# A change to a kernel

A Trainium2 kernel in raw Bass. Each change is traced through the code before it is run; then its result is given, and at the end why.

## The inputs

From the reference program:

~~~python
D_MODEL = 1024
BATCH = 1
SEQ = 512
DEPTH = 1
HEAD_DIM = 64
MIX_WIDTH = D_MODEL
NSA_WIDTH = MIX_WIDTH // 2
DSA_WIDTH = MIX_WIDTH - NSA_WIDTH
NSA_HEADS = NSA_WIDTH // HEAD_DIM
NSA_KV_HEADS = 2
NSA_KV_W = NSA_KV_HEADS * HEAD_DIM
DSA_HEADS = DSA_WIDTH // HEAD_DIM
DSA_KV_HEADS = 2
DSA_KV_W = DSA_KV_HEADS * HEAD_DIM
IDX_HEADS = 4
IDX_DIM = 64
CMP_BLOCK = 32
CMP_STRIDE = 16
CMP_HIDDEN = 256
SEL_BLOCK = 64
SEL_TOPN = 16
WINDOW = 512
DSA_TOPK_MAX = 256
ROPE_THETA = 10000.0
EPS = 1e-6
Q_BLOCK = 128
SEL_Q_BLOCK = 64
NEG = -1e30
FORCE = 1e6
ATTN_SCALE = HEAD_DIM ** -0.5
IN_WIDTHS = (NSA_WIDTH, NSA_KV_W, NSA_KV_W, NSA_KV_W, NSA_KV_W, NSA_KV_W, NSA_KV_W,
             3 * NSA_HEADS, NSA_WIDTH,
             DSA_WIDTH, DSA_KV_W, DSA_KV_W, IDX_HEADS * IDX_DIM, IDX_DIM, IDX_HEADS, DSA_WIDTH)
IN_COLS = sum(IN_WIDTHS)
DEPTH_2 = 2
LRU_WIDTH = D_MODEL
LRU_BLOCKS = 8
LRU_BLOCK_W = LRU_WIDTH // LRU_BLOCKS
CONV_W = 4
LRU_C = 8.0
MLA_HEADS = 8
def setup_inputs(seed=0):
    out = dict(first_inputs(seed))
    for name, value in second_inputs(seed + 1).items():
        if name != "x":
            out[name + "_2"] = value
    return out
def setup_inputs(seed=0):
    import zlib
    import numpy as np
    out = dict(_drawn_inputs(seed))
    spreads = {}
    factors = {'norm_gain': 8.0,
     'nsa_q_gain': 8.0,
     'nsa_kc_gain': 31.504,
     'nsa_ks_gain': 8.0,
     'nsa_kw_gain': 8.0,
     'cmp_pe_k': 8.0,
     'cmp_k_b1': 29.639,
     'cmp_pe_v': 12.041,
     'cmp_v_b1': 64.0,
     'dsa_q_gain': 8.0,
     'dsa_k_gain': 8.0,
     'conv_b_2': 200.0,
     'lru_ba_2': 200.0,
     'lru_bx_2': 200.0,
     'q_norm_g_2': 64.0,
     'kv_norm_g_2': 64.0,
     'final_norm_g_2': 143.72,
     'b_ada_2': 7.228,
     'conv_w_2': 7.153,
     'lru_wa_2': 64.0,
     'lru_wx_2': 22.332,
     'lru_a_param_2': 64.0,
     'w_ffn_in_2': 8.0,
     'w_ffn_out_2': 8.0}
    for name, (base, spread) in spreads.items():
        noise = np.random.default_rng([zlib.crc32(name.encode()), seed]).standard_normal(out[name].shape)
        drawn = base * np.exp(spread * noise) if base else spread * noise
        out[name] = __import__('jax').numpy.asarray(drawn.astype(out[name].dtype))
    for name, factor in factors.items():
        out[name] = (out[name] * factor).astype(out[name].dtype)
    return out
~~~

## The kernel

This version passes the check below. Parts that the changes do not touch are left out, as marked.

~~~python
import math
from contextlib import ExitStack
import numpy as np
import concourse.bass as bass
from concourse import mybir
ALU = mybir.AluOpType
ACT = mybir.ActivationFunctionType
F32 = mybir.dt.float32
F32R = mybir.dt.float32r
BF16 = mybir.dt.bfloat16
I32 = mybir.dt.int32
AX_X = mybir.AxisListType.X
P = 128
D = 1024
KD = D // P
S = 512
NT = S // P
HEADS = 8
DH = 64
# ... lines 20 to 28 left out
LAYERS = 2
# ... lines 30 to 34 left out
RAW_RING = 7
SPLIT_RING = 4
ADA = 48
def stream_order():
    order = []
    ada = [("ada", 0, i) for i in range(ADA)]
    for g in P1_ORDER:
        for s in range(4):
            order.append(("p1", g, s))
            if g in (1, 4):
                order.append(ada.pop(0))
        if g in (2, 3):
            order += [("cw", g - 2, s) for s in range(4)]
# ... lines 48 to 55 stand in the diff
            order += [("xl", layer, 2 * q), ("xl", layer, 2 * q + 1), ("ga", layer, q), ("lg", layer, q)]
        order += [("ga", layer, n) for n in range(4, KD)]
        order += [("gb", layer, n) for n in range(KD)]
        order += [("kvq", layer, s) for s in range(4)]
        order += [("uv", layer), ("uqr", layer)]
        order += [("hd", layer, n) for n in range(4)]
        order += [("o2", layer, n) for n in range(KD)]
        for half in range(2):
            for f in range(half * FH, half * FH + FH):
                for kind in ("fg", "fu"):
                    order.append((kind, layer, f))
                    if ada:
                        order.append(ada.pop(0))
            for s in range(FH):
                order.append(("fo", layer, half, s))
                if ada:
# ... lines 72 to 78 stand in the diff
WEIGHTS = [key for key in STREAM if key[0] not in ("ada", "cw")]
WSLOT = {key: n for n, key in enumerate(WEIGHTS)}
# ... lines 81 to 86 stand in the diff
    anchors = [("p1", g, 3) for g in P1_ORDER] + [("o1", n) for n in range(KD)]
    for half in range(2):
        anchors += [("fu", 0, f) for f in range(half * FH, half * FH + FH)]
        anchors += [fo_slot(0, half, n) for n in range(KD)]
    anchors = list(dict.fromkeys(anchors))
    out = {}
    for layer in range(LAYERS):
# ... lines 94 to 100 stand in the diff
    return out
MODS = mod_points()
# ... lines 103 to 109 stand in the diff
    "p_norm", "hid_lo", "w_used",
# ... lines 111 to 117 stand in the diff
    return "read_dve" if v % 4 == 3 else "read_act"
UNITS2 = [(h, qt) for h in range(HEADS) for qt in range(NT)]
def program(nc, a, known):
    note = {}
    with ExitStack() as ctx:
# ... lines 123 to 142 left out
        vec1 = small("vec1", [P, 3 * KD], F32)
        par = small("par", [P, LAYERS, PCOLS], F32)
        mod = small("mod", [P, LAYERS, ADA], F32)
# ... lines 146 to 156 left out
        rsum = small("rsum", [P, 8], F32)
        coef = small("coef", [P, 8], F32)
        gate = small("gate", [P, NT, 28], F32)
        kst = small("kst", [P, 3, NT * 8], F32)
        W0 = (cur[0] + 63) // 64 * 64
        def w(name, shape, dt, kb):
            return at(name, shape, dt, W0 + kb * KB)
# ... lines 164 to 179 left out
        TAB = w("TAB", [P, 2, NT, DH], F32, 69.25)
        CS1 = w("CS1", [P, 2, NT, HALF], F32, 71.25)
# ... lines 182 to 187 stand in the diff
        pe2 = w("pe2", [P, 2, 16], F32, 91)
        cscmp = w("cscmp", [P, 2, HALF], F32, 91.125)
# ... lines 190 to 192 left out
        MIX = w("MIX", [P, NT, D], F32, 8)
        PT1 = w("PT1", [P, RING, S], F32, 52)
# ... lines 195 to 215 left out
        PT2 = w("PT2", [P, 2, NT, S], F32, 72)
# ... lines 217 to 219 left out
        CQH = at("CQH", [P, 2, S], F32R, 25 * KB)
        CKH = at("CKH", [P, S], F32R, 29 * KB)
# ... lines 222 to 232 left out
        landed = [ctx.enter_context(nc.semaphore(f"slot_landed{i}")) for i in range(RAW_RING)]
        sem = {name: ctx.enter_context(nc.semaphore(name)) for name in SEMAPHORES}
        step = sem["step"]
        count = dict.fromkeys(SEMAPHORES, 0)
        def mark(name, *key, by=1):
            count[name] += by
            note[(name,) + key] = count[name]
            return by
        def value(*key):
            if known and key not in known:
                raise KeyError(key)
            return known.get(key, 1)
        def own():
            count["step"] += 1
            return count["step"]
        def ring(key):
            return SLOT[key] % RAW_RING
        def loads(key):
            return 16 * (SLOT[key] // RAW_RING + 1)
# ... lines 252 to 254 left out
        def raw(key):
            return RAW[SLOT[key] % RAW_RING]
# ... lines 257 to 260 left out
        def bank_of(*key):
            return bank[known.get(("bank",) + key, 0)]
# ... lines 263 to 266 left out
        def _(sp):
            def load(dst, src):
                sp.dma_start(dst, src).then_inc(sem["consts"], mark("consts", by=16))
# ... lines 270 to 272 left out
            for s in range(4):
                sp.dma_start(RAW[s][:], a["stream"][s]).then_inc(landed[s], 16)
# ... lines 275 to 291 left out
            for s in range(4, RAW_RING):
                sp.dma_start(RAW[s][:], a["stream"][s]).then_inc(landed[s], 16)
            with sp.Fori(1, len(STREAM) // RAW_RING) as i:
                for s in range(RAW_RING):
                    sp.wait_ge(sem["passed"], i * RAW_RING + (s + 1 - RAW_RING))
                    sp.dma_start(RAW[s][:], a["stream"][bass.ds(i * RAW_RING + s, 1)].rearrange(
                        "o p c -> (o p) c")).then_inc(landed[s], 16)
            for k in range(KD):
                sp.wait_ge(sem["normed"], value("normed", "fin", k))
                sp.dma_start(a["out"][:, k, :], YA[:, k, :]).then_inc(sem["stored"], mark("stored", k, by=16))
            sp.wait_ge(sem["stored"], 16 * KD)
        @block.gpsimd
        def _(pool):
            at_slot = [0]
            def pass_through(key, ahead=SPLIT_RING - 1):
                pass_to(SLOT[WEIGHTS[min(WSLOT[key] + ahead, len(WEIGHTS) - 1)]] + 1)
# ... lines 308 to 314 stand in the diff
                    else:
                        pool.wait_ge(sem["w_hi"], value("w_hi", *k))
                        nc.gpsimd.tensor_tensor(lo(k)[:], raw(k)[:], hi(k)[:].bitcast(F32),
                                                ALU.subtract).then_inc(sem["passed"], mark("passed", *k))
                        at_slot[0] += 1
                        continue
                    pool.wait_ge(sem["passed"], max(1, count["passed"]))
# ... lines 322 to 327 stand in the diff
                        pass_through(key_of(k))
                    pool.wait_ge(sem["square"], value("square", tag, k))
                    if k > 1:
                        pool.wait_ge(sem["sq_added"], value("sq_added", tag, k - 1))
                    nc.gpsimd.tensor_tensor(total[:], sq[:, 0, :] if k == 1 else total[:],
                                            sq[:, k % 2, :], ALU.add).then_inc(
                        sem["sq_added"], mark("sq_added", tag, k))
            nc.gpsimd.memset(VBLK[:], 0.0).then_inc(sem["pool_set"], mark("pool_set", 0))
            nc.gpsimd.memset(KC2[:], 0.0).then_inc(sem["pool_set"], mark("pool_set", 1))
            pool.wait_ge(sem["consts"], value("consts", "all"))
            for kv in range(2):
                pass_through(("p1", (4, 2)[kv], 3))
                pool.wait_ge(sem["read_act"], value("read_act", "tc", kv))
                if kv:
                    pool.wait_ge(sem["full"], value("full", "hid", 0))
# ... lines 343 to 347 left out
            pass_through(("p1", 6, 3), 0)
            pool.wait_ge(sem["full"], value("full", "p1", 6, NT - 1))
# ... lines 350 to 358 stand in the diff
                    sem["gmix"], mark("gmix", qt))
            add_squares("m0", SQT, SQ2, lambda k: ("o1", k))
            for layer in range(LAYERS):
                pass_through(("kvq", layer, 3))
                pool.wait_ge(sem["ya_gated"], value("ya_gated", layer, KD - 1))
                pool.wait_ge(sem["passed"], max(1, count["passed"]))
                nc.gpsimd.memset(KPE[DH:P, 0, :], 0.0)
                nc.gpsimd.memset(KPE[0:DH, 1, :], 0.0).then_inc(sem["pool_set"], mark("pool_set", "kpe", layer))
                pool.wait_ge(sem["pool_set"], value("pool_set", "kpe", layer))
# ... lines 368 to 371 left out
        def _(act):
            split_next = [0]
            def split_through(key, ahead=SPLIT_RING - 1):
                last = min(WSLOT[key] + ahead, len(WEIGHTS) - 1)
                while split_next[0] <= last:
                    k = WEIGHTS[split_next[0]]
                    act.wait_ge(landed[ring(k)], loads(k))
                    if split_next[0] >= SPLIT_RING:
                        act.wait_ge(*last_use(WEIGHTS[split_next[0] - SPLIT_RING]))
                    nc.scalar.activation(hi(k)[:], raw(k)[:], ACT.Copy).then_inc(sem["w_hi"], mark("w_hi", *k))
                    split_next[0] += 1
            def evict(dst, *key, func=ACT.Copy, **kw):
                act.wait_ge(sem["full"], value("full", *key))
                b = bank_of(*key)
                n = int(np.prod(dst.shape[1:]))
                return nc.scalar.activation(dst, b[0:dst.shape[0], 0:n], func, **kw).then_inc(
                    sem["read_act"], mark("read_act", *key))
            def square(tag, k, sq):
# ... lines 390 to 392 left out
                nc.scalar.activation(sq[:, k % 2, :], X[:, k, :], ACT.Square).then_inc(
                    sem["square"], mark("square", tag, k))
            def norm_hi(tag, tmp, shift):
                for k in range(KD):
                    act.wait_ge(sem["normed"], value("normed", tag, k))
# ... lines 398 to 408 left out
            act.wait_ge(sem["consts"], value("consts", "all"))
# ... lines 410 to 420 left out
                    act.wait_ge(sem["full"], value("full", "p1", g, tt))
# ... lines 422 to 426 left out
                            sem["read_act"], mark("read_act", "p1", g, tt))
# ... lines 428 to 439 left out
                act.wait_ge(sem["full"], value("full", "tc", kv))
                b = bank_of("tc", kv)
                act.wait_ge(sem["pool_set"], value("pool_set", 1))
# ... lines 443 to 447 left out
                last.then_inc(sem["read_act"], mark("read_act", "tc", kv))
# ... lines 449 to 466 left out
            act.wait_ge(sem["full"], value("full", "co", 1))
            b = bank_of("co", 1)
            act.wait_ge(sem["pool_set"], value("pool_set", 0))
# ... lines 470 to 473 left out
            last.then_inc(sem["read_act"], mark("read_act", "co", 1))
            evict_group(5)
            evict_group(6)
            for i in range(3):
                act.wait_ge(sem["full"], value("full", "tk", i))
                b = bank_of("tk", i)
                nc.scalar.activation(KT[0:DH, 2 * i, :], b[0:DH, :], ACT.Copy)
                nc.scalar.activation(KT[DH:P, 2 * i + 1, :], b[DH:P, :], ACT.Copy).then_inc(
                    sem["read_act"], mark("read_act", "tk", i))
            for i in range(4):
                evict(QNT[:, i, :], "tqn", i)
            act.wait_ge(sem["full"], value("full", "tkc"))
            b = bank_of("tkc")
            nc.scalar.activation(KCT[0:DH, :], b[0:DH, 0:NCMP], ACT.Copy)
            nc.scalar.activation(KCT[DH:P, :], b[0:DH, NCMP:2 * NCMP], ACT.Copy).then_inc(
                sem["read_act"], mark("read_act", "tkc"))
            act.wait_ge(step, value("angles"))
            nc.scalar.activation(cs2[:], cs2[:], ACT.Sin).then_inc(sem["cos_sin"], mark("cos_sin"))
            for qt in range(NT):
                act.wait_ge(sem["cmp_shift"], value("cmp_shift", qt))
                nc.scalar.activation(PC[:, qt % 2], PC[:, qt % 2], ACT.Exp).then_inc(
                    sem["cmp_exp"], mark("cmp_exp", qt))
# ... lines 496 to 504 stand in the diff
                    if u >= RING:
                        act.wait_ge(sem["full"], value("full", "t", 1, u - RING))
                    act.wait_ge(sem["full"], value("full", "s", 1, u))
                    b = bank_of("s", 1, u)
# ... lines 509 to 518 stand in the diff
                nc.scalar.activation(HH[:, i, :], b[:], ACT.Copy).then_inc(sem["mix_hi"], mark("mix_hi", i))
            for n in range(KD):
                split_through(("o1", n))
                act.wait_ge(sem["x_new"], value("x_new", "m0", n))
                square("m0", n, SQT)
            for layer in range(LAYERS):
# ... lines 525 to 529 left out
                for q in range(4):
                    split_through(("xl", L, 2 * q))
                    for n in (2 * q, 2 * q + 1):
# ... lines 533 to 535 left out
                            act.wait_ge(sem["full"], value("full", "li", L, n - 2))
                        nc.scalar.activation(XCH[:, n % 2, :], XC[:, n, :], ACT.Copy).then_inc(
# ... lines 538 to 541 left out
                    for n in (2 * q, 2 * q + 1):
                        evict(LR[:, n, :], "lr", L, n, func=ACT.Sigmoid, bias=vec(PBA + n))
                        evict(LI[:, n, :], "li", L, n, func=ACT.Sigmoid, bias=vec(PBX + n))
                        act.wait_ge(sem["read_act"], value("read_act", "lr", L, n))
                        nc.scalar.activation(YA[:, n, :], LR[:, n, :], ACT.Tanh, scale=csc[:, L, n:n + 1]).then_inc(
                            sem["tanh"], mark("tanh", L, n))
                for n in range(KD):
                    act.wait_ge(sem["tanh"], value("tanh", L, n))
                    nc.scalar.activation(LR[:, n, :], LR[:, n, :], ACT.Exp, scale=csc[:, L, n:n + 1]).then_inc(
# ... lines 551 to 554 left out
                for n in range(KD):
                    act.wait_ge(sem["one_aa"], value("one_aa", L, n))
                    nc.scalar.activation(YA[:, n, :], YA[:, n, :], ACT.Sqrt, scale=-1.0).then_inc(
                        sem["mult"], mark("mult", L, n))
# ... lines 559 to 563 left out
                act.wait_ge(sem["full"], value("full", "kvq", L, NT - 1))
                for tt in range(NT):
                    evict(KVR[:, tt, :], "kvq", L, tt)
                for i in range(3):
                    act.wait_ge(sem["full"], value("full", "tc2", L, i))
                    b = bank_of("tc2", L, i)
                    dst = CQH[:, i, :] if i < 2 else CKH[:]
                    nc.scalar.activation(dst, b[:], ACT.Identity, scale=vec(PQG + i)).then_inc(
                        sem["c_hi"], mark("c_hi", L, i))
                act.wait_ge(sem["full"], value("full", "tc2", L, 3))
                b = bank_of("tc2", L, 3)
                nc.scalar.activation(KPE[0:DH, 0, :], b[0:DH, :], ACT.Copy)
                nc.scalar.activation(KPE[DH:P, 1, :], b[0:DH, :], ACT.Copy).then_inc(
                    sem["read_act"], mark("read_act", "tc2", L, 3))
                split_through(("uv", L))
                for tt in range(NT):
                    for half in range(2):
                        evict(V2[:, tt, half * 512:(half + 1) * 512], "v", L, tt, half)
                for tt in range(NT):
                    evict(QRR[:, tt, :], "qr", L, tt, scale=float(QK) ** -0.5)
                split_through(("uqr", L))
                for h in range(2):
                    evict(QN[:, h, :], "qn", L, h, scale=float(QK) ** -0.5)
# ... lines 587 to 592 stand in the diff
                        act.wait_ge(sem["nmax"], value("nmax", 2 + L, u))
                        if u >= RING:
                            act.wait_ge(sem["full"], value("full", "t", 2 + L, u - RING))
                        act.wait_ge(sem["full"], value("full", "s", 2 + L, u))
                        b = bank_of("s", 2 + L, u)
                        nc.scalar.activation(P2[:, u % RING, 0:n], b[:, 0:n], ACT.Exp,
# ... lines 599 to 616 stand in the diff
                        nc.scalar.activation(YH[:, h, :], YT[:, h % 2, :], ACT.Copy).then_inc(
                            sem["y_hi"], mark("y_hi", L, h))
                    if u < len(UNITS2):
                        h, qt = UNITS2[u]
                        if qt == 1 and 1 <= h < HEADS - 1:
                            split_through(("hd", L, (h + 1) // 2))
                            act.wait_ge(sem["full"], value("full", "s", 2 + L, 4 * (h - 1) + 3))
# ... lines 624 to 629 left out
                for half in range(2):
                    for f in range(half * FH, half * FH + FH):
# ... lines 632 to 637 left out
                        nc.scalar.activation(HDH[:, f % FH, :], HF[:, f % 2, :], ACT.Copy).then_inc(
                            sem["hid_hi"], mark("hid_hi", L, f))
                    for n in range(KD):
                        split_through(fo_slot(L, half, n))
                        if half == 1:
                            tag = next_norm(L)
                            act.wait_ge(sem["x_new"], value("x_new", tag, n))
                            square(tag, n, SQT)
                        else:
                            act.wait_ge(sem["x_half"], value("x_half", L, n))
        @block.vector
# ... lines 649 to 655 stand in the diff
            def ada_one():
                k = ada_list[ada_next[0]]
                _, layer, i = k
                cb, r = divmod(i, 8)
                acc = ACC[:, cb % 2, :]
                c = vec1[:, 2 * KD + r:2 * KD + r + 1]
                dve.wait_ge(landed[ring(k)], loads(k))
                if r == 0:
                    if cb >= 2:
                        dve.wait_ge(sem["full"], value("full", "mod", layer, cb - 2))
                    elif layer:
                        dve.wait_ge(sem["full"], value("full", "mod", layer - 1, ADA // 8 - 2 + cb))
                    ins = V.tensor_scalar(acc, raw(k)[:], c, None, ALU.mult)
                else:
                    dve.wait_ge(sem["ada"], value("ada", layer, i - 1))
                    ins = V.scalar_tensor_tensor(out=acc, in0=raw(k)[:], scalar=c, in1=acc, op0=ALU.mult,
                                                 op1=ALU.add)
                ins.then_inc(sem["ada"], mark("ada", layer, i))
                ada_next[0] += 1
            def mods(key):
                for layer, cb in MODS.get(key, ()):
                    dve.wait_ge(sem["full"], value("full", "mod", layer, cb))
                    b = bank_of("mod", layer, cb)
                    V.tensor_tensor(mod[:, layer, 8 * cb:8 * cb + 8], b[:, 0:8],
                                    par[:, layer, PB_ADA + 8 * cb:PB_ADA + 8 * cb + 8], ALU.add).then_inc(
                        sem["read_dve"], mark("read_dve", "mod", layer, cb))
                    if cb in (1, 4):
                        dve.wait_ge(sem["read_dve"], value("read_dve", "mod", layer, cb))
# ... lines 684 to 702 left out
            def norm(tag, tmp, gain, shift):
                dve.wait_ge(sem["full"], value("full", "ss", tag))
                b = bank_of("ss", tag)
                V.tensor_scalar(stat[:, 0, :], b[:, 0:NT], 1.0 / D, EPS, ALU.mult, ALU.add).then_inc(
                    sem["read_dve"], mark("read_dve", "ss", tag))
                dve.wait_ge(sem["read_dve"], value("read_dve", "ss", tag))
                rsqrt(stat[:, 1, :], stat[:, 0, :], stat[:, 2, :])
                note[("rstd", tag)] = count["step"]
                dve.wait_ge(sem["full"], value("full", "rb", tag))
                b = bank_of("rb", tag)
                for k in range(KD + 1):
                    if k < KD:
                        dst = tmp(k)
# ... lines 716 to 719 left out
                        ins.then_inc(sem["normed"], mark("normed", tag, k))
# ... lines 721 to 756 left out
            def tmp4(i, x4, buf=None):
                _, A, B, _ = x4.shape
# ... lines 759 to 765 left out
            def head_rstd(x4, col, n):
# ... lines 767 to 769 left out
                _, A, B, _ = x4.shape
# ... lines 771 to 779 left out
                dve.wait_ge(sem["full"], value("full", "o", 2 + L, h))
# ... lines 781 to 790 left out
                dve.wait_ge(sem["square"], value("square", "n1", k))
                if k > 1:
                    dve.wait_ge(sem["n1_added"], value("n1_added", "n1", k - 1))
                V.tensor_tensor(SQS[:], RELU[:, 0, :] if k == 1 else SQS[:], RELU[:, k % 2, :], ALU.add).then_inc(
                    sem["n1_added"], mark("n1_added", "n1", k))
            dve.wait_ge(sem["consts"], value("consts", "all"))
# ... lines 797 to 831 left out
                dve.wait_ge(sem["read_act"], value("read_act", "p1", 0, t + 1))
# ... lines 833 to 875 left out
                        dve.wait_ge(sem["read_act"], value("read_act", "p1", 1, 3))
# ... lines 877 to 889 left out
                    dve.wait_ge(sem["read_act"], value("read_act", "p1", g, t))
# ... lines 891 to 899 left out
                dve.wait_ge(sem["full"], value("full", "idx", qt, 0))
                b = bank_of("idx", qt, 0)
                V.tensor_scalar(SCORE[:, 0:n], b[:, 0:n], 0.0, gate[:, qt, 24:25], ALU.max, ALU.mult).then_inc(
                    sem["read_dve"], mark("read_dve", "idx", qt, 0))
                dve.wait_ge(sem["read_dve"], value("read_dve", "idx", qt, 0))
                for h in range(1, 4):
                    dve.wait_ge(sem["read_act"], value("read_act", "idx", qt, h))
# ... lines 907 to 937 left out
            dve.wait_ge(sem["read_act"], value("read_act", "co", 0))
# ... lines 939 to 955 left out
            for i in range(4):
                dve.wait_ge(sem["full"], value("full", "tqd", i))
                b = bank_of("tqd", i)
                V.tensor_copy(QDT[:, i, :], b[:]).then_inc(sem["read_dve"], mark("read_dve", "tqd", i))
            for qt in range(NT + 2):
                if qt < NT:
                    pc = PC[:, qt % 2]
                    if qt >= 2:
                        dve.wait_ge(sem["full"], value("full", "ct", qt - 2))
                    for g in range(2):
                        dve.wait_ge(sem["full"], value("full", "cs", qt, g))
                        b = bank_of("cs", qt, g)
                        V.tensor_tensor(pc[:, 4 * g:4 * g + 4], b[:, 0:P].rearrange("p (h c) -> p h c", c=NCMP),
                                        spread(cmask[:, qt, :], "p (o c) -> p o c", [P, 4, NCMP]), ALU.add).then_inc(
                            sem["read_dve"], mark("read_dve", "cs", qt, g))
                    dve.wait_ge(sem["read_dve"], value("read_dve", "cs", qt, 1))
# ... lines 972 to 978 left out
                    V.reciprocal(CST[:, 2, :], CST[:, 1, :]).then_inc(step, 1)
# ... lines 980 to 988 left out
                if v >= 0:
                    dve.wait_ge(sem["full"], value("full", "cpv", v))
                    b = bank_of("cpv", v)
# ... lines 992 to 999 stand in the diff
                    dve.wait_ge(sem["full"], value("full", "s", 1, u))
                    b = bank_of("s", 1, u)
                    V.tensor_reduce(nmax[:, u % 8:u % 8 + 1], b[:, 0:n], AX_X, ALU.max, negate=True).then_inc(
                        sem["nmax"], mark("nmax", 1, u))
                v = u - T_LAG
                if 0 <= v < nU and evictor(v) == "read_dve":
                    n = (UNITS1[v][3] + 1) * P
                    dve.wait_ge(sem["full"], value("full", "t", 1, v))
                    b = bank_of("t", 1, v)
                    dve.wait_ge(sem["full"], value("full", *(("o", 1, v - RING) if v >= RING else ("cpv", 3))))
# ... lines 1010 to 1036 stand in the diff
                dve.wait_ge(sem["mix_hi"], value("mix_hi", i))
# ... lines 1038 to 1044 stand in the diff
                    sem["x_new"], mark("x_new", "m0", n))
                mods(("o1", n)) if n < KD - 1 else None
            ada_through(("xl", 0, 0))
            mods(("o1", KD - 1))
            for layer in range(LAYERS):
# ... lines 1050 to 1054 left out
                    dve.wait_ge(sem["full"], value("full", "xl", L, n))
# ... lines 1056 to 1081 left out
                        dve.wait_ge(sem["read_act"], value("read_act", "li", L, KD - 1))
# ... lines 1083 to 1085 left out
                    dve.wait_ge(sem["mult"], value("mult", L, n))
# ... lines 1087 to 1094 left out
                        dve.wait_ge(sem["read_act"], value("read_act", "ga", L, n))
                    V.tensor_tensor(YA[:, n, :], YA[:, n, :], SG[:, n, :], ALU.mult).then_inc(
                        sem["ya_gated"], mark("ya_gated", L, n))
                dve.wait_ge(sem["read_act"], value("read_act", "kvq", L, NT - 1))
# ... lines 1099 to 1127 left out
                    dve.wait_ge(sem["full"], value("full", "tc2", L, i))
# ... lines 1129 to 1133 left out
                        sem["read_dve"], mark("read_dve", "tc2", L, i))
                for t in range(NT):
                    dve.wait_ge(sem["read_act"], value("read_act", "qr", L, t))
# ... lines 1137 to 1140 left out
                    dve.wait_ge(sem["full"], value("full", "kn", L, h))
                    b = bank_of("kn", L, h)
                    V.tensor_copy(KN[:, h, :], b[:]).then_inc(sem["read_dve"], mark("read_dve", "kn", L, h))
                nU = len(UNITS2)
                for u in range(nU + O_LAG):
                    if u < nU:
                        n = (UNITS2[u][1] + 1) * P
                        dve.wait_ge(sem["full"], value("full", "s", 2 + L, u))
# ... lines 1149 to 1152 left out
                    if 0 <= v < nU:
                        n = (UNITS2[v][1] + 1) * P
                        cc = coef[:, v % 8:v % 8 + 1]
                        dve.wait_ge(sem["read_act"], value("read_act", "s", 2 + L, v))
# ... lines 1157 to 1165 left out
                            dve.wait_ge(sem["full"], value("full", "o", 2 + L, h - 2))
                        dve.wait_ge(sem["full"], value("full", "t", 2 + L, v))
# ... lines 1168 to 1170 left out
                            sem["read_dve"], mark("read_dve", "t", 2 + L, v))
# ... lines 1172 to 1176 left out
                            dve.wait_ge(sem["full"], value("full", "s", 2 + L, 4 * (h - 1) + 3))
                            dve.wait_ge(sem["full"], value("full", "kn", L, h + 1))
                            b = bank_of("kn", L, h + 1)
                            V.tensor_copy(KN[:, (h + 1) % 2, :], b[:]).then_inc(
                                sem["read_dve"], mark("read_dve", "kn", L, h + 1))
# ... lines 1182 to 1184 left out
                    dve.wait_ge(sem["full"], value("full", "o2", L, n))
# ... lines 1186 to 1193 left out
                        dve.wait_ge(sem["read_act"], value("read_act", "fg", L, f))
                        dve.wait_ge(sem["full"], value("full", "fu", L, f))
# ... lines 1196 to 1205 left out
                        dve.wait_ge(sem["full"], value("full", "fo", L, half, n))
# ... lines 1207 to 1218 left out
        def _(pe):
# ... lines 1220 to 1246 left out
                return ins.then_inc(sem["full"], mark("full", *key))
# ... lines 1248 to 1259 left out
                        pe.wait_ge(sem["passed"], value("passed", *slot))
# ... lines 1261 to 1274 left out
            def tokens(kind, slots, width, tag):
                b = [claim(*kind, tt) for tt in range(NT)]
                for s, slot in enumerate(slots):
                    pe.wait_ge(sem["passed"], value("passed", *slot))
# ... lines 1279 to 1299 left out
            def norm(tag, total):
                adder = "n1_added" if tag == "n1" else "sq_added"
                pe.wait_ge(sem[adder], value(adder, tag, KD - 1))
                pe.wait_ge(sem["consts"], value("consts", "all"))
# ... lines 1304 to 1312 left out
                                            stat[:, 1, tt:tt + 1].broadcast_to([P, P]), ident[:], start=True,
                                            stop=True)
# ... lines 1315 to 1321 stand in the diff
                                                start=True, stop=True)
                    full(last, "mod", layer, cb)
# ... lines 1324 to 1326 left out
            def index(qt):
                n = (qt + 1) * P
                for h in range(4):
                    pe.wait_ge(sem["read_act"], value("read_act", "ti", 2))
                    b = claim("idx", qt, h)
                    r = slice(DH * (h % 2), DH * (h % 2) + DH)
                    full(nc.tensor.matmul(b[:, 0:n], QIT[r, h // 2, qt * P:(qt + 1) * P], KIT[r, 0:n],
                                          start=True, stop=True), "idx", qt, h)
            def hidden(kv):
                pe.wait_ge(sem["ca"], value("ca", kv, 15))
                b = claim("hid", kv)
                for i in range(16):
                    slot = ("cw", kv, i // 4)
                    pe.wait_ge(landed[ring(slot)], loads(slot))
# ... lines 1341 to 1426 left out
            for u in range(nU + O_LAG):
                mods(("att", u))
                if u < nU:
                    br, j, g, qt = UNITS1[u]
# ... lines 1431 to 1449 left out
                if v >= 0:
                    br, j, g, qt = UNITS1[v]
# ... lines 1452 to 1598 left out
def lay_out(v):
    A = {k: np.asarray(x) for k, x in v.items()}
# ... lines 1601 to 1631 left out
    for L in range(LAYERS):
# ... lines 1633 to 1659 left out
        ada = A["w_ada_2"][L].reshape(KD, P, 6, 1024)
# ... lines 1661 to 1671 left out
    vec1 = np.concatenate([col(A["norm_gain"][0]), col(A["final_norm_g_2"]), col(A["c_2"][0])], 1)
# ... lines 1673 to 1708 left out
~~~

## The check

Each version is built for the chip and then run in the instruction-level simulator with its race detector on. The run must end, and the outputs must be finite and agree with the reference within bounds. A version can fail by a data race, a semaphore race, a deadlock, NaN or inf, wrong values, a read of memory that it has not written, or a refusal by the build. The simulator fills memory that was never written with NaN and refuses most reads of bytes that still belong to an earlier tile. The race detector takes semaphore waits and drains, with what follows from them, as order. Queue order serves between TensorE's matmuls and transposes, except in the row-tile case below; on another engine it does not order a compute instruction's write after an earlier compute instruction's read, whatever the distance. It also counts as data races, when nothing orders them, two engines on one PSUM bank and 32-partition quadrant, reads included; two matmuls from different row tiles of one tiling mode into one bank and quadrant; and two Pool instructions in which different Q7 cores both read or both write the same 16 partitions, the cores being counted from each operand's start partition. A wait on an engine's compute instruction covers its earlier compute instructions. Most reads of SBUF or PSUM bytes last written under another tensor's name are refused, padding included.

## Change 1, to the kernel above

~~~diff
--- before.py
+++ after.py
@@ -48,8 +48,7 @@
     order += [ada.pop(0) for _ in ATT_ADA]
     for n in range(KD):
         order.append(("o1", n))
-        if ada:
-            order += [ada.pop(0), ada.pop(0)]
+        order += [ada.pop(0) for _ in range((2, 3, 3, 3, 3, 2, 0, 0)[n])]
     for layer in range(LAYERS):
         ada = [("ada", layer + 1, i) for i in range(ADA)] if layer + 1 < LAYERS else []
         for q in range(4):
@@ -72,7 +71,7 @@
                     order.append(ada.pop(0))
         assert not ada
     return order
-ATT_ADA = tuple(range(2, 86, 3))
+ATT_ADA = tuple(range(2, 74, 3))
 P1_ORDER = (0, 1, 4, 2, 3, 5, 6)
 STREAM = stream_order()
 SLOT = {key: n for n, key in enumerate(STREAM)}
@@ -81,6 +80,8 @@
 assert len(STREAM) % RAW_RING == 0
 def fo_slot(layer, half, n):
     return ("fo", layer, half, (n * FH + FH - 1) // 8)
+def in_attention(key):
+    return key[:2] == ("ada", 0) and 8 <= key[2] < 8 + len(ATT_ADA)
 def next_norm(layer):
     return f"m{layer + 1}" if layer + 1 < LAYERS else "fin"
 def mod_points():
@@ -94,7 +95,7 @@
         for cb in range(ADA // 8):
             last = 8 * cb + 7
             if layer == 0 and 8 <= last < 8 + len(ATT_ADA):
-                key = ("att", ATT_ADA[last - 8] + 2)
+                key = ("att", ATT_ADA[last - 8] + 4)
             else:
                 key = next(k for k in anchors if SLOT[k] > SLOT[("ada", layer, last)] + 1)
             out.setdefault(key, []).append((layer, cb))
@@ -103,7 +104,7 @@
 PB_ADA, PCONV_W, PCONV_B, PBA, PBX, PA, PQG, PKVG, PCOLS = 0, 48, 80, 88, 96, 104, 112, 114, 115
 G_Q, G_KC, G_KS, G_KW, G_QD, G_KD, G_ONE, G_ROWS = 0, 1, 2, 3, 4, 5, 6, 7
 SEMAPHORES = (
-    "step", "consts", "x_in", "passed", "normed", "stored", "ada", "w_hi", "square", "sq_added", "n1_added", "x_in_2", "pool_set",
+    "step", "consts", "x_in", "passed", "normed", "stored", "ada", "w_hi", "square", "sq_added", "n1_added", "x_in_2", "ada_scaled", "ada_sum", "pool_set",
     "read_act", "full", "ca", "read_dve", "gmix", "h_hi", "lru_par", "lru_w", "topk", "iscore", "cos_sin",
     "cmp_shift", "cmp_exp", "nmax", "mix_hi", "x_new", "conv", "xc_hi", "tanh", "lru_a", "one_aa", "mult",
     "ya_gated", "c_hi", "y_full", "y_hi", "hid", "hid_hi", "x_half", "h_lo", "yb", "y_lo", "cmp_p", "xc_lo",
@@ -111,7 +112,7 @@
 )
 UNITS1 = [(b, j, g, qt) for b in (0, 1) for j in range(4) for qt in range(NT) for g in range(2)]
 UNITS1 += [(2, j, g, qt) for qt in range(NT) for j in range(4) for g in range(2)]
-O1_SPLITS = (85, 89, 93)
+O1_SPLITS = (75, 80, 88)
 T_LAG, O_LAG = 3, 4
 RING = 4
 def evictor(v):
@@ -182,6 +183,8 @@
         TMP = w("TMP", [P, 2, S], F32, 72.25)
         SQS = w("SQS", [P, S], F32, 76.25)
         ACC = w("ACC", [P, 2, 1024], F32, 78.25)
+        ADA_T = w("ADA_T", [P, 1024], F32, 72.25)
+        ADA_T2 = w("ADA_T2", [P, 1024], F32, 60)
         gains = w("gains", [P, G_ROWS, DH], F32, 86.25)
         cb1 = w("cb1", [P, 2, CMP_HID], F32, 88)
         cw2 = w("cw2", [P, 2, 2, DH], F32, 90)
@@ -308,7 +311,9 @@
             def pass_to(end):
                 while at_slot[0] < end:
                     k = STREAM[at_slot[0]]
-                    if k[0] == "ada":
+                    if in_attention(k):
+                        pool.wait_ge(sem["ada_scaled"], value("ada_scaled", k[2]))
+                    elif k[0] == "ada":
                         pool.wait_ge(sem["ada"], value("ada", *k[1:]))
                     elif k[0] == "cw":
                         pool.wait_ge(*last_use(k))
@@ -322,6 +327,14 @@
                     pool.sem_inc(sem["passed"], 1)
                     count["passed"] += 1
                     at_slot[0] += 1
+                    if in_attention(k) and k[2] % 8:
+                        add_ada(k[2])
+            def add_ada(i):
+                acc = ACC[:, i // 8 % 2, :]
+                if i % 8 > 1:
+                    pool.wait_ge(sem["ada_sum"], value("ada_sum", i - 1))
+                nc.gpsimd.tensor_tensor(acc, acc, (ADA_T, ADA_T2)[i % 2][:], ALU.add).then_inc(
+                    sem["ada_sum"], mark("ada_sum", i))
             def add_squares(tag, sq, total, key_of=None):
                 for k in range(1, KD):
                     if key_of:
@@ -350,9 +363,8 @@
             for i in range(3):
                 nc.gpsimd.memset(KT[DH:P, 2 * i, :], 0.0)
                 nc.gpsimd.memset(KT[0:DH, 2 * i + 1, :], 0.0).then_inc(sem["pool_set"], mark("pool_set", 2 + i))
+            pass_through(("o1", 0), 0)
             for qt in range(NT):
-                ready = UNITS1.index((2, 3, 1, qt)) + 3
-                pass_to(SLOT[("ada", 0, 8)] + sum(u < ready for u in ATT_ADA))
                 pool.wait_ge(sem["read_dve"], value("read_dve", "o", 1, UNITS1.index((2, 3, 1, qt))))
                 pool.wait_ge(sem["read_act"], value("read_act", "p1", 6, qt))
                 nc.gpsimd.tensor_tensor(MIX[:, qt, :], MIX[:, qt, :], Z[:, qt, :], ALU.mult).then_inc(
@@ -496,9 +508,29 @@
                 if qt >= 1:
                     evict(PT1[:, qt - 1, 0:256], "ct", qt - 1)
             evict(PT1[:, 3, 0:256], "ct", 3)
+            def scale_ada(i):
+                k = ("ada", 0, i)
+                cb, row = divmod(i, 8)
+                act.wait_ge(landed[ring(k)], loads(k))
+                if row == 0:
+                    dst = ACC[:, cb % 2, :]
+                    if cb == 1:
+                        act.wait_ge(step, value("setup"))
+                    else:
+                        act.wait_ge(sem["full"], value("full", "mod", 0, cb - 2))
+                else:
+                    dst = (ADA_T, ADA_T2)[i % 2][:]
+                    if i >= 11:
+                        act.wait_ge(sem["ada_sum"], value("ada_sum", i - 2 if row > 2 else i - row - 1))
+                nc.scalar.activation(dst, raw(k)[:], ACT.Identity, scale=vec1[:, 2 * KD + row:2 * KD + row + 1]).then_inc(
+                    sem["ada_scaled"], mark("ada_scaled", i))
             for u in range(len(UNITS1) + T_LAG):
                 if u in O1_SPLITS:
                     split_through(("o1", O1_SPLITS.index(u)), 0)
+                v = u - T_LAG
+                if v >= 0 and evictor(v) == "read_act":
+                    act.wait_ge(sem["full"], value("full", *(("o", 1, v - RING) if v >= RING else ("cpv", 3))))
+                    evict(PT1[:, v % RING, 0:(UNITS1[v][3] + 1) * P], "t", 1, v)
                 if u < len(UNITS1):
                     n = (UNITS1[u][3] + 1) * P
                     act.wait_ge(sem["nmax"], value("nmax", 1, u))
@@ -509,10 +541,8 @@
                     nc.scalar.activation(PR[:, u % RING, 0:n], b[:, 0:n], ACT.Exp, bias=nmax[:, u % 8:u % 8 + 1],
                                          accum_out=rsum[:, u % 8:u % 8 + 1]).then_inc(
                         sem["read_act"], mark("read_act", "s", 1, u))
-                v = u - T_LAG
-                if v >= 0 and evictor(v) == "read_act":
-                    act.wait_ge(sem["full"], value("full", *(("o", 1, v - RING) if v >= RING else ("cpv", 3))))
-                    evict(PT1[:, v % RING, 0:(UNITS1[v][3] + 1) * P], "t", 1, v)
+                if u in ATT_ADA:
+                    scale_ada(8 + ATT_ADA.index(u))
             for i in range(KD):
                 act.wait_ge(sem["full"], value("full", "tm", i))
                 b = bank_of("tm", i)
@@ -587,6 +617,18 @@
                 for i in range(4):
                     evict(QRT[:, i, :], "tq", L, i)
                 for u in range(len(UNITS2) + O_LAG):
+                    v = u - T_LAG
+                    if 0 <= v < len(UNITS2) and evictor(v) == "read_act":
+                        h, qt = UNITS2[v]
+                        if h >= 2:
+                            act.wait_ge(sem["full"], value("full", "o", 2 + L, h - 2))
+                        act.wait_ge(sem["full"], value("full", "t", 2 + L, v))
+                        b = bank_of("t", 2 + L, v)
+                        n = (qt + 1) * P
+                        nc.scalar.activation(
+                       PT2[:, h % 2, 0:qt + 1, qt * P:(qt + 1) * P],
+                       b[:, 0:n].rearrange("p (k q) -> p k q", k=qt + 1), ACT.Copy).then_inc(
+                            sem["read_act"], mark("read_act", "t", 2 + L, v))
                     if u < len(UNITS2):
                         h, qt = UNITS2[u]
                         n = (qt + 1) * P
@@ -599,18 +641,6 @@
                                              bias=nmax[:, u % 8:u % 8 + 1],
                                              accum_out=rsum[:, u % 8:u % 8 + 1]).then_inc(
                             sem["read_act"], mark("read_act", "s", 2 + L, u))
-                    v = u - T_LAG
-                    if 0 <= v < len(UNITS2) and evictor(v) == "read_act":
-                        h, qt = UNITS2[v]
-                        if h >= 2:
-                            act.wait_ge(sem["full"], value("full", "o", 2 + L, h - 2))
-                        act.wait_ge(sem["full"], value("full", "t", 2 + L, v))
-                        b = bank_of("t", 2 + L, v)
-                        n = (qt + 1) * P
-                        nc.scalar.activation(
-                       PT2[:, h % 2, 0:qt + 1, qt * P:(qt + 1) * P],
-                       b[:, 0:n].rearrange("p (k q) -> p k q", k=qt + 1), ACT.Copy).then_inc(
-                            sem["read_act"], mark("read_act", "t", 2 + L, v))
                     if u >= 7 and (u - 7) % 4 == 0:
                         h = (u - 7) // 4
                         act.wait_ge(sem["y_full"], value("y_full", L, h))
@@ -649,7 +679,7 @@
         def _(dve):
             V = nc.vector
             ada_next = [0]
-            ada_list = [k for k in STREAM if k[0] == "ada"]
+            ada_list = [k for k in STREAM if k[0] == "ada" and not in_attention(k)]
             def ada_through(key, behind=1):
                 while ada_next[0] < len(ada_list) and SLOT[ada_list[ada_next[0]]] <= SLOT[key] + behind:
                     ada_one()
@@ -992,8 +1022,6 @@
                     V.tensor_copy(MIX[:, v, 0:512], b[:]).then_inc(sem["read_dve"], mark("read_dve", "cpv", v))
             nU = len(UNITS1)
             for u in range(nU + O_LAG):
-                if u in ATT_ADA:
-                    ada_one()
                 mods(("att", u - 1))
                 if u < nU:
                     n = (UNITS1[u][3] + 1) * P
@@ -1010,27 +1038,31 @@
                     V.tensor_copy(PT1[:, v % RING, 0:n], b[:, 0:n]).then_inc(
                         sem["read_dve"], mark("read_dve", "t", 1, v))
                 v = u - O_LAG
-                if v >= 0:
-                    br, j, g, qt = UNITS1[v]
-                    head = 4 * g + j
-                    cc = coef[:, v % 8:v % 8 + 1]
+                if v >= 0 and v % 2:
+                    br, j, _, qt = UNITS1[v]
+                    cc = coef[:, (v - 1) % 8:v % 8 + 1]
                     dve.wait_ge(sem["read_act"], value("read_act", "s", 1, v))
-                    V.reciprocal(cc, rsum[:, v % 8:v % 8 + 1]).then_inc(step, 1)
-                    dve.wait_ge(step, own())
-                    dve.wait_ge(sem["full"], value("full", "o", 1, v))
-                    b = bank_of("o", 1, v)
+                    V.reciprocal(cc, rsum[:, (v - 1) % 8:v % 8 + 1]).then_inc(step, 1)
+                    dve.wait_ge(step, own())
                     if br < 2:
-                        V.tensor_tensor(cc, cc, gate[:, qt, 3 * head + 1 + br:3 * head + 2 + br], ALU.mult).then_inc(
-                            step, 1)
+                        c = 3 * j + 1 + br
+                        V.tensor_tensor(cc, cc, gate[:, qt, c:c + 13:12], ALU.mult).then_inc(step, 1)
                         dve.wait_ge(step, own())
-                        dst = MIX[:, qt, head * DH:(head + 1) * DH]
-                        V.scalar_tensor_tensor(out=dst, in0=b[:, 0:DH], scalar=cc, in1=dst, op0=ALU.mult,
-                                               op1=ALU.add).then_inc(
-                            sem["read_dve"], mark("read_dve", "o", 1, v))
-                    else:
-                        dst = MIX[:, qt, (8 + head) * DH:(9 + head) * DH]
-                        V.tensor_scalar(dst, b[:, 0:DH], cc, None, ALU.mult).then_inc(
-                            sem["read_dve"], mark("read_dve", "o", 1, v))
+                    for g in range(2):
+                        unit = v - 1 + g
+                        cc = coef[:, unit % 8:unit % 8 + 1]
+                        dve.wait_ge(sem["full"], value("full", "o", 1, unit))
+                        b = bank_of("o", 1, unit)
+                        head = 4 * g + j
+                        if br < 2:
+                            dst = MIX[:, qt, head * DH:(head + 1) * DH]
+                            V.scalar_tensor_tensor(out=dst, in0=b[:, 0:DH], scalar=cc, in1=dst, op0=ALU.mult,
+                                                   op1=ALU.add).then_inc(
+                                sem["read_dve"], mark("read_dve", "o", 1, unit))
+                        else:
+                            dst = MIX[:, qt, (8 + head) * DH:(9 + head) * DH]
+                            V.tensor_scalar(dst, b[:, 0:DH], cc, None, ALU.mult).then_inc(
+                                sem["read_dve"], mark("read_dve", "o", 1, unit))
             for i in range(KD):
                 dve.wait_ge(sem["full"], value("full", "tm", i))
                 b = bank_of("tm", i)
@@ -1038,7 +1070,7 @@
                 V.tensor_tensor(HL[:, i, :], b[:], HH[:, i, :].bitcast(F32), ALU.subtract).then_inc(
                     sem["read_dve"], mark("read_dve", "tm", i))
             for n in range(KD):
-                ada_through(("o1", n), 5)
+                ada_through(("o1", n), 6)
                 dve.wait_ge(sem["full"], value("full", "o1", n))
                 b = bank_of("o1", n)
                 V.tensor_tensor(X[:, n, :], X[:, n, :], b[:], ALU.add).then_inc(
@@ -1315,7 +1347,10 @@
                 full(last, "rb", tag)
             def mods(key):
                 for layer, cb in MODS.get(key, ()):
-                    pe.wait_ge(sem["ada"], value("ada", layer, 8 * cb + 7))
+                    if in_attention(("ada", layer, 8 * cb + 7)):
+                        pe.wait_ge(sem["ada_sum"], value("ada_sum", 8 * cb + 7))
+                    else:
+                        pe.wait_ge(sem["ada"], value("ada", layer, 8 * cb + 7))
                     b = claim("mod", layer, cb)
                     for c in range(8):
                         last = nc.tensor.matmul(b[:, c:c + 1], ACC[:, cb % 2, c * P:(c + 1) * P], ones[:, 0:1],
~~~

### Trace

1. The diff in order.
- `stream_order`: the `ada` entries after `o1` become (2,3,3,3,3,2,0,0).
- `ATT_ADA` drops to `range(2, 74, 3)`. `in_attention` is added, and the attention mod point becomes `+ 4`.
- Semaphores `ada_scaled` and `ada_sum` are added. `O1_SPLITS` becomes (75, 80, 88).
- New SBUF names: `ADA_T` at 72.25 KB and `ADA_T2` at 60 KB, 4 KB each.
- Pool: waits `ada_scaled`, runs `add_ada`, and passes through `("o1", 0)` before the `gmix` loop.
- ACT: `scale_ada` is added, and the `t` eviction moves before the exp in both attention loops.
- DVE: attention `ada_one` is removed, the `o` work runs in pairs, and `ada_through` uses 6.
- PE: `mods` waits `ada_sum` for attention chunks.

2. Stream totals. `range(2,74,3)` has 24 entries, 2 to 71. With 8 in p1 and 2+3+3+3+3+2 = 16 in o1 that makes 48 = `ADA`. Stream length is unchanged, so the modulo-7 assert holds. `in_attention` covers i = 8..31, exactly cb 1, 2 and 3.

3. Does Pool read complete data? i=8 (u=2): ACT writes `ACC[:, 1, :]`. i=9 (u=5): ACT writes `ADA_T2`. Pool waits `ada_scaled` for 9, which covers 8, then adds. For i=10 it waits `ada_scaled` 10 and, by `if i % 8 > 1`, `ada_sum` 9. At i=17 the base row came from i=16, covered by `ada_scaled` 17. Both temporaries are written under their own names before Pool reads them.

4. Can ACT overwrite a temporary early? i=11 waits sum 9, the last `ADA_T2` reader. i=12 waits sum 10. i=17 (row 1) waits i-row-1 = 15, the last `ADA_T2` reader. i=18 (row 2) also waits 15, covering reader 14 of `ADA_T`. i=19 waits 17. i=31 waits 29. Every reuse has a wait.

5. `ACC` halves. i=16 waits `full` of mod (0,0) and i=24 that of (0,1), whose PE matmuls waited `ada_sum` 15. DVE's next chunk is i=32 (cb 4), which waits mod (0,2). i=40 waits mod (0,3), issued by PE at att 71+4 = 75. The other points are 27 and 51. PE at 27 needs sum 15, scaled by ACT at u=23, so no cycle forms.

6. Slot recycling. Pool increments `passed` only after ACT's `ada_scaled`, so the raw slot has been read. The following add reads only temporaries. SP may then refill safely.

7. Ring progress near o1. Call the slot of o1 0 X. Then o1 1..7 sit at X+3, 7, 11, 15, 19, 22, 23. Slot n lands once `passed` >= n-6. The split at u=88 needs X+7, hence o1 0 passed. Pool does that before any `gmix`, needing only the ACT split at u=75. DVE n=0 reaches X+6 (i=32..36), which needs X passed. n=1 reaches X+9, needing X+3. ACT n=0 splits o1 3 (X+11), needing X+5, supplied by DVE's i=34. ACT n=1 splits o1 4 (X+15), needing X+9, supplied by i=37 in DVE n=1. Pool k=1 stalls at i=42 (X+14) until DVE n=3, which depends only on PE's o1 2, already passed. DVE n=4 reaches X+21, needing X+15, so i=42 suffices. No wait closes a loop.

8. Does delaying `gmix` 0 until after u=75 block attention? Its visible consumers are the `tm` results, each spanning all four token tiles, after attention. The PE lines are left out; nothing printed needs it earlier.

9. Mod points after attention. cb 4 ends at i=39 (X+10), so its key is o1 4, and DVE produced it by n=2. cb 5 ends at i=47 (X+21), key o1 7, produced at n=4. Both precede their PE waits.

10. DVE pairs. Adjacent units differ in g in all three branches, and odd v has g=1. `gate[:, qt, c:c + 13:12]` takes c and c+12; head 4+j is exactly 12 columns further. The largest stop is 11+13 = 24, inside 28. `coef[:, (v - 1) % 8:v % 8 + 1]` is two columns, including v=7 (6:8) and v=95 (6:8). `read_act` of unit v covers v-1's `rsum`.

11. Are the eight-deep statistics safe? At iteration u the previous wait on `s` reached at least u-6, covering `nmax` reader u-8. ACT's exp u waits `nmax` u, after the reciprocal for u-8. For `coef`, the `own()` wait of pair v-6 covers the reads of pair v-8. DVE queue order is not being used.

12. The even `o` bank is held until the next iteration. DVE then needs s(u+1) before releasing it. `claim` is left out; with eight banks, one further claim does not force reuse of that bank under rotation. `MIX` writes carry `read_dve` for each unit, and Pool waits the odd last unit of each tile, such as 71.

13. ACT reorder. Eviction of t(u-3) waits `full` t(u-3), which needs exp(u-3) and possibly s(u), not exp(u). exp(u) waits t(u-4). The same holds for `UNITS2`; the moved block keeps its o and t waits. Each increment remains in ACT order and is counted there.

14. Aliasing. `ADA_T` spans 72.25 to 76.25, exactly `TMP`; `SQS` begins at 76.25. `ADA_T2` starts where `PT1` (52 to 60) ends; other tenants of 60 to 64 are left out. ACT's first temporary write follows `nmax` 5 and `full` of s 5, hence earlier DVE and PE work. `PT2` begins at 72 but only after o1 work, which follows Pool's sums. The wait on `value("setup")` names a note from left-out lines.

15. Legality. ACT Identity with a [P,1] fp32 scale is a supported form; Pool adds SBUF fp32 only, as the Trainium skill's GPSIMD Engine Reference requires by denying that engine PSUM. Each in-place add keeps every Q7 core on its own partitions.

16. No printed line yields a fault. The riskiest access is ACT refilling `ADA_T`/`ADA_T2` while Pool sums, closed by `i - 2 if row > 2 else i - row - 1`. What remains is the unseen tenant at 60 KB and `claim`. The forecast is a pass.

Verdict before the run: it passes the check (chance of passing: 77 in 100).

### Result

The version passed the check.

## Why change 1 passed

A near version read memory that it had not written, or went out of bounds:

~~~text
RuntimeError: Attempt to read data for sbuf tensor ACC_111 (id: 68) accessed memory that's potentially conflicting with
  - XCH_137 (line 127, 
~~~

From that version to this one:

~~~diff
--- before.py
+++ after.py
@@ -49,5 +49,5 @@
     for n in range(KD):
         order.append(("o1", n))
-        order += [ada.pop(0), ada.pop(0)]
+        order += [ada.pop(0) for _ in range((2, 3, 3, 3, 3, 2, 0, 0)[n])]
     for layer in range(LAYERS):
         ada = [("ada", layer + 1, i) for i in range(ADA)] if layer + 1 < LAYERS else []
@@ -113,5 +113,5 @@
 UNITS1 = [(b, j, g, qt) for b in (0, 1) for j in range(4) for qt in range(NT) for g in range(2)]
 UNITS1 += [(2, j, g, qt) for qt in range(NT) for j in range(4) for g in range(2)]
-O1_SPLITS = (75, 80, 85)
+O1_SPLITS = (75, 80, 88)
 T_LAG, O_LAG = 3, 4
 RING = 4
@@ -1071,5 +1071,5 @@
                     sem["read_dve"], mark("read_dve", "tm", i))
             for n in range(KD):
-                ada_through(("o1", n), 5)
+                ada_through(("o1", n), 6)
                 dve.wait_ge(sem["full"], value("full", "o1", n))
                 b = bank_of("o1", n)
~~~

The easiest break was the last modulation chunk, layer 0 `cb` 5, which ends at `("ada", 0, 47)`. `mod_points` takes the first anchor with `SLOT[k] > SLOT[("ada", layer, last)] + 1`, and that anchor is where PE reads `ACC`.

Take `("o1", 0)` at slot X. In the near version, `order += [ada.pop(0), ada.pop(0)]` puts `("o1", 7)` at X+21 and `("ada", 0, 47)` at X+23. An anchor above X+24 is needed. No `o1` slot qualifies, so the key falls to a later `("fu", 0, f)`. That lies after the recurrent section, where ACT writes `XCH[:, n % 2, :]`. The message names this pair: a read of `ACC_111` meets bytes belonging to `XCH_137`. The reader is likely the PE matmul on `ACC[:, cb % 2, c * P:(c + 1) * P]`.

Here `(2, 3, 3, 3, 3, 2, 0, 0)[n]` puts `("ada", 0, 47)` at X+21 and `("o1", 7)` at X+23. Since 23 > 22, the key is `("o1", 7)`, ahead of the `xl` work.

The deciding rule comes from the check: most reads of bytes last written under another tensor's name are refused, and this matmul's would be. The anchor rule comes from the code. Before the change only 12 `ada` entries were left for `o1`; they ended at X+17, so `("o1", 7)` at X+19 qualified.

The trace in hindsight. The forecast was right. Step 9 decided it: its slots X+10 and X+21 and its keys `("o1", 4)` and `("o1", 7)` recount correctly. It tested only that the data were produced before PE's wait, and step 14 left out the overlap of `ACC` with `XCH`, so the real risk was closed by number but not named.

Step 6 is false in "The following add reads only temporaries": `nc.gpsimd.tensor_tensor(acc, acc, ...)` reads one `ACC` half and one temporary. Neither is a raw slot, so its conclusion stands.

Steps 8, 12 and 14 rested on left-out lines: the PE consumers, `claim`, the tenants at 60 KB and the `setup` note. The pass settles these for the checker; a chip run is not run.

To carry over. When a weight stream is reordered and read points are derived from slot positions, recompute the anchor of the last chunk and check that no write of any tensor sharing the accumulator's bytes falls between the chunk's accumulation and its read.
